# A change to a kernel

A Trainium2 kernel in raw Bass. Each change is traced through the code before it is run; then its result is given, and at the end why.

## The inputs

From the reference program:

~~~python
D_MODEL = 2048
BATCH = 1
SEQ = 256
DEPTH = 1
GDN_HEADS = 8
GDN_HEAD_DIM = 128
GDN_WIDTH = GDN_HEADS * GDN_HEAD_DIM
CONV_WIDTH = 4
GDN_CHUNK = 64
MOBA_HEADS = 8
MOBA_HEAD_DIM = 128
MOBA_WIDTH = MOBA_HEADS * MOBA_HEAD_DIM
MOBA_BLOCK = 256
MOBA_TOPK = 3
MOBA_QCHUNK = 128
NORM_EPS = 1e-6
NEG_INF = -1e30
SPLITS = (3 * GDN_WIDTH, GDN_WIDTH, GDN_HEADS, GDN_HEADS, 3 * MOBA_WIDTH, MOBA_WIDTH, D_MODEL, D_MODEL)
IN_WIDTH = 3 * GDN_WIDTH + GDN_WIDTH + 2 * GDN_HEADS + 3 * MOBA_WIDTH + MOBA_WIDTH + 2 * D_MODEL
D_MIX = D_MODEL
ROPE_THETA = 10000.0
RMS_EPS = 1e-6
NEG_INF_2 = -1e30
TINY = 1e-30
Q_BLOCK = 128
WIDTH_A = D_MIX // 2
HEAD_DIM_A = 128
N_HEADS_A = WIDTH_A // HEAD_DIM_A
N_KV_A = 2
GROUP_A = N_HEADS_A // N_KV_A
KV_A = N_KV_A * HEAD_DIM_A
CMP_BLOCK = 32
CMP_STRIDE = 16
CMP_HIDDEN = 256
SEL_BLOCK = 64
SEL_TOPK = 16
SEL_Q_CHUNK = 32
WIN_A = 512
FORCE_SCORE = 1e4
WIDTH_B = D_MIX - WIDTH_A
HEAD_DIM_B = 64
N_HEADS_B = WIDTH_B // HEAD_DIM_B
def setup_inputs(seed=0):
    out = dict(first_inputs(seed))
    for name, value in second_inputs(seed + 1).items():
        if name != "x":
            out[name + "_2"] = value
    return out
def setup_inputs(seed=0):
    import zlib
    import numpy as np
    out = dict(_drawn_inputs(seed))
    spreads = {}
    factors = {'cmp_k_w1_2': 3.62,
     'cmp_k_w2_2': 3.755,
     'cmp_k_pos_2': 8.0,
     'cmp_v_pos_2': 7.268,
     'sinks_2': 33.8,
     'norm_g_2': 8.0,
     'final_g_2': 32.793}
    for name, (base, spread) in spreads.items():
        noise = np.random.default_rng([zlib.crc32(name.encode()), seed]).standard_normal(out[name].shape)
        drawn = base * np.exp(spread * noise) if base else spread * noise
        out[name] = __import__('jax').numpy.asarray(drawn.astype(out[name].dtype))
    for name, factor in factors.items():
        out[name] = (out[name] * factor).astype(out[name].dtype)
    return out
~~~

## The kernel

This version passes the check below. Parts that the changes do not touch are left out, as marked.

~~~python
from contextlib import ExitStack
import numpy as np
import concourse.bass as bass
from concourse import mybir
F32 = mybir.dt.float32
F32R = mybir.dt.float32r
ALU = mybir.AluOpType
ACT = mybir.ActivationFunctionType
AXX = mybir.AxisListType.X
P = 128
SEQ = 256
NT = SEQ // P
D = 2048
KT = D // P
HEADS = 8
QUAD = 4
COLS = 512
PIECE_KT = 2
GDN_W = 1024
CONV = 4
# ... lines 21 to 44 left out
    def event(self, *key):
        self.n += self.step
        assert key not in self.seen, (self.name, key)
        self.seen[key] = self.n
        return self.sem, self.step
    def after(self, *key):
        if self.known is None:
            return self.sem, 1
        return self.sem, self.known[key]
# ... lines 54 to 59 left out
def groups():
# ... lines 61 to 68 left out
    for h in range(2):
        for n, part in enumerate("qk"):
# ... lines 71 to 79 left out
    for h in range(2):
        for n, part in enumerate("qk"):
# ... lines 82 to 118 left out
PIECES = []
END = {}
for _g, _group in enumerate(GROUPS):
    _own = [(_g, _k, _n, _i == 0, _i == len(_group.runs) - 1) for _i, (_k, _n) in enumerate(_group.runs)]
    if _group.kind == "cmp":
        _first = next(_m for _m, _piece in enumerate(PIECES) if GROUPS[_piece[0]].name == ("qb", 0))
        _turn = CMP_RUN + CMP_EVERY
        _first += CMP_EVERY + (0 if _group.name[1] == "k" else len(_own) // CMP_RUN * _turn)
        for _i, _piece in enumerate(_own):
# ... lines 128 to 130 left out
for _no, _piece in enumerate(PIECES):
    if _piece[4]:
        END[GROUPS[_piece[0]].name] = _no
TICKS = len(PIECES)
FULL = [_no for _no, _piece in enumerate(PIECES) if GROUPS[_piece[0]].kind != "cmp"]
FULL += range(TICKS, TICKS + 40)
LAST = 40
# ... lines 138 to 148 left out
    if tick == 0 or tick >= TICKS or tick not in FULL or tick == FINAL - 2 or -3 <= tick - BORDER <= 4:
        return None
    no = FULL[FULL.index(tick) + AHEAD]
    return no if no < TICKS else None
def conv_end(part, h):
    return END[("conv", part, h) if (part, h) == ("v", 1) else ("conv", part, h, 1)]
def plan():
    steps = [[] for _ in range(TICKS + LAST)]
    def at(tick, *step):
        steps[tick].append(step)
    for n in range(3, KT // 2):
        at(n - 2, "x_flip", n)
    for n in range(4):
        at((4, 5, 6, 6)[n], "sq1", n)
    at(6, "small_rows")
    at(7, "norm1")
    at(8, "r1_diag")
    at(10, "r1_row")
# ... lines 167 to 179 stand in the diff
        for part in "qk":
            for n in range(2):
                c = END[("conv", part, h, n)]
                at(c + 1, "raw_out", part, h, n)
                at(c + 2, "conv", part, h, n)
            at(c + 4, "conv_silu", part, h)
            at(c + 5, "conv_back", part, h)
            at(c + 7, "token_out", part, h)
        c = conv_end("v", h)
        if h == 0:
            at(END[("conv", "v", 0, 0)] + 1, "v_raw", 0, 0)
        at(c + 1, "v_raw", h, 1)
        at(c + 1, "v_shift", h)
        for n, later in enumerate(V_TICKS[h]):
            at(c + later, "v_tap", h, n)
        at(c + later + 1, "v_silu", h)
        at(c + later + 2 + h, "v_out", h)
    at(c + later + 1, "inv_zero")
    base = conv_end("v", 1) + 8
# ... lines 199 to 207 left out
    for h in range(2):
        for t in range(NT):
            s = base + 4 * h + 2 * t
            for n, step in enumerate(("lift", "pair_y", "pair_t", "join_y", "join_t")):
# ... lines 212 to 222 left out
    at(conv_end("v", 1) + 5, "z_norm", 0)
    at(conv_end("v", 1) + 25, "z_norm", 1)
# ... lines 225 to 248 left out
    for tick, ahead in ((-3, (-1, 1)), (-2, (0, 2)), (-1, (3,)), (0, (4,))):
        for n in ahead:
            if n == 4:
                at(c, "y_last", 1)
                at(c, "h2_hi", 1, 0)
                at(c, "h2_lo", 1, 0)
                at(c, "residual", 0, 1)
            at(c + tick, "split", c + n)
            if n == 3:
                at(c - 1, "h2_hi", 0, 0)
    at(c - 2, "y_last", 0)
# ... lines 260 to 266 left out
    at(c + 2, "h2_hi", 0, 1)
# ... lines 268 to 271 left out
    at(c + 2, "h2_hi", 1, 1)
# ... lines 273 to 276 left out
    at(c + 3, "split", c + 5)
    at(c + 3, "sq2", 0)
    at(c + 4, "h2_rows", 2)
    for t in range(NT):
        at(c + 4, "residual", 3, t)
    at(c + 4, "split", c + 6)
    at(c + 5, "sq2", 1)
    for t in range(NT):
        at(c + 5, "h2_flip", 3, t)
    at(c + 6, "h2_rows", 3)
    at(c + 6, "sq2", 2)
    at(c + 6, "sq2", 3)
# ... lines 289 to 318 left out
    for n, part in enumerate("kv"):
# ... lines 320 to 325 left out
    for m, name in enumerate((("zb", 0), ("zb", 1), ("za", 0), ("za", 1))):
# ... lines 327 to 335 left out
    at(FINAL - 3, "split", FINAL)
    at(FINAL - 2, "tail", 0)
    at(FINAL, "tail", 1)
    for tick in steps:
        tick.sort(key=lambda step: (step[0], step[-1]) not in (("att", 1), ("att", 2), ("catt", 2)))
    return steps
# ... lines 342 to 366 left out
def build(nc, known, ins, out):
    ctx = ExitStack()
    with ctx:
# ... lines 370 to 376 left out
        ctx.enter_context(nc.sbuf_tensor("arena", [P, (end - start) // 4 - 16], F32))
# ... lines 378 to 403 left out
        r1_row = place("r1_row", [P, SEQ], F32)
# ... lines 405 to 416 left out
        beta, g, gcum, ngcum, eg = (bit(NT * HEADS) for _ in range(5))
        k_v, k_low, k_beg = (bit(NT * HEADS) for _ in range(3))
# ... lines 419 to 424 left out
        cmx, cden, crden = bit(NT * HEADS), bit(NT * HEADS), bit(NT * HEADS)
        def tiles(ap, n):
            return ap.rearrange("p (t n) -> p t n", n=n)
        cursor[0] += (start - cursor[0]) % PHASE
        R0 = cursor[0]
        def arena(name, shape, dtype, kb):
            size = int(np.prod(shape[1:])) * 4
            assert R0 + kb * 1024 + size <= end, (name, kb, size, end - R0)
            return place(name, shape, dtype, R0 + int(kb * 1024))
        q_t = arena("q_t", [P, HEADS, SEQ], F32, 0)
        k_t = arena("k_t", [P, HEADS, SEQ], F32, 8)
        oa_hi = arena("oa_hi", [P, HEADS, SEQ], F32R, 0)
        oa_lo = arena("oa_lo", [P, HEADS, SEQ], F32R, 8)
        k_tok = arena("k_tok", [P, NT, HEADS, P], F32, 16)
        v_tok = arena("v_tok", [P, NT, HEADS, P], F32, 24)
        inv_t = arena("inv_t", [P, HEADS, NT, P], F32, 32)
        attn_t = arena("attn_t", [P, HEADS, NT, P], F32, 40)
# ... lines 442 to 447 stand in the diff
        small_block = arena("small_block", [2 * NT * 4 * QUAD, BLOCK, BLOCK], F32, 100)
        small_term = arena("small_term", [2 * NT * 4 * QUAD, BLOCK * BLOCK // 4], F32, 104)
        delta_u, delta_s, delta_r = (arena(f"delta_{n}", [P, QUAD, P], F32, 100 + 2 * i) for i, n in enumerate("usr"))
        delta_sq = arena("delta_sq", [P, NT, QUAD, P], F32, 100)
        raw = arena("raw", [P, QUAD, SEQ], F32, 48)
        cv = arena("cv", [P, QUAD, SEQ], F32, 52)
        v_late = [arena("v_raw", [P, NT, COLS], F32, 80)]
        v_late += [arena(f"v_late{j}", [P, NT, COLS], F32, kb) for j, kb in ((1, 32), (2, 36), (3, 84))]
        v_rows = arena("v_rows", [P, 2, CONV, COLS], F32, 64)
        sq = arena("sq", [P, NT, QUAD, P], F32, 60)
        x_in = arena("x_in", [P, NT, D], F32, 48)
        norm_rows = arena("norm_rows", [KT, P], F32, 64)
        norm_col = arena("norm_col", [P, KT], F32, 72)
        mzs = arena("mzs", [P, NT, HEADS, P], F32, 56)
        m_t = {"q": arena("mq_t", [P, HEADS, SEQ], F32, 64), "k": arena("mk_t", [P, HEADS, SEQ], F32, 72)}
        ob_hi = arena("ob_hi", [P, HEADS, SEQ], F32R, 64)
        ob_lo = arena("ob_lo", [P, HEADS, SEQ], F32R, 72)
# ... lines 465 to 485 left out
        kt2 = {n: arena(f"{n}_t", [P, 2, SEQ], F32, 8 + 2 * i) for i, n in enumerate(("kc", "vc", "ks", "kw"))}
        v2 = {n: arena(f"{n}_tok", [P, NT, 2, P], F32, 48 + 2 * i) for i, n in enumerate(("vs", "vw"))}
        kb_t = arena("kb_t", [P, 2, SEQ], F32, 52)
        vb = arena("vb", [P, NT, 2, 64], F32, 56)
        hs = {p: arena(f"hs_{p}", [P, 2, 2 * CMP_PAD], F32, 57 + 0.5 * i) for i, p in enumerate("kv")}
# ... lines 491 to 497 left out
        blk = {p: arena(f"blk_{p}", [P, CMP_L, 32], F32, 16 + 4 * i) for i, p in enumerate("kv")}
# ... lines 499 to 508 left out
        aux = ctx.enter_context(nc.psum_tensor("aux", [P, AUX, COLS], F32))
        block_scratch = [nc.dram_tensor(f"{n}_scratch", [4, NT, HEADS, BLOCK, BLOCK], F32, kind="Internal").ap()
                         for n in ("block", "solved")]
        g_scratch, k_scratch = (nc.dram_tensor(f"{n}_row_scratch", [NT * HEADS, P], F32, kind="Internal").ap()
# ... lines 513 to 532 left out
        pe_did = signal("pe_did")
        act_did = signal("act_did")
        dve_did = signal("dve_did")
        pool_did = signal("pool_did")
# ... lines 537 to 540 left out
        g_away, g_back = signal("g_away", 16), signal("g_back", 16)
        k_away, k_back = ([signal(f"k_{n}{h}", 16) for h in range(2)] for n in ("away", "back"))
# ... lines 543 to 603 left out
        def piece_source(no, col=None, cols=None):
            g, k0, n, _, _ = PIECES[no]
# ... lines 606 to 609 left out
            return w[k0 * P:(k0 + n) * P, col:col + cols].rearrange("(k p) c -> p k c", p=P)
# ... lines 611 to 622 left out
        def _(sp):
# ... lines 624 to 654 left out
            for n, (to, source) in enumerate(loads):
# ... lines 656 to 683 left out
                            P)).then_inc(*v_rows_ready[h].event(j))
                if 0 <= no - TABLES < len(tables):
                    to, source = tables[no - TABLES]
                    sp.dma_start(to, source).then_inc(*block2_rows.event(no - TABLES))
            store = out[0].rearrange("(t p) d -> p t d", p=P)
            for t in range(NT):
                for m in range(2):
                    cols = slice(m * COLS, (m + 1) * COLS)
                    sp.wait_ge(*dve_did.after("finish", t, m))
                    sp.dma_start(store[:, t, cols], y3[:, t, cols]).then_inc(*stored.event(t, m))
            sp.wait_ge(*stored.after(NT - 1, 1))
            sp.wait_ge(*stored_half.after(NT - 1))
        @block.gpsimd
        def _(pool):
            n_chain = [0]
            def link(ins_):
                n_chain[0] += 1
# ... lines 701 to 706 stand in the diff
                pool.memset(v_late_[j][0:CONV, 0], 0.0).then_inc(*pool_did.event("v_zero", j))
            def root(dst, src, scale, key):
                n = dst.shape[-1]
                link(pool.tensor_scalar(dst, src, scale, EPS, ALU.mult, ALU.add))
                pool.tensor_tensor(dst, dst, half[:, 0:n], ALU.pow).then_inc(*pool_did.event(*key))
            def norm1():
                pool.wait_ge(*dve_did.after("sum1"))
                root(r1, tot, 1.0 / D, ("r1",))
            def token_out(part, h):
                if part == "q":
                    pool.wait_ge(*dve_did.after("ssq", "q", h))
                    pool.tensor_scalar(q_eps[h], q_ssq[h], EPS / SCALE ** 2, EPS * EPS / SCALE ** 2, ALU.mult,
                                       ALU.add).then_inc(*pool_did.event("q_eps", h))
                if part == "k":
                    pool.wait_ge(*dve_did.after("ssq", "k", h))
                    root(k_r[h], k_ssq[h], 1.0, ("k_r", h))
# ... lines 723 to 728 stand in the diff
                link(pool.tensor_tensor(low, by_v, r, ALU.mult))
                link(pool.tensor_tensor(by_beg, low, tiles(eg, HEADS)[:, :, quad(h)], ALU.mult))
                pool.tensor_scalar(low, low, -1.0, None, ALU.mult).then_inc(*pool_did.event("k_scale", h))
            def blocks_away(h, t):
                pool.wait_ge(*dve_did.after("tri", h, t))
                for b in range(4):
# ... lines 735 to 743 stand in the diff
                t, first = n // 2, n % 2 * QUAD
                pool.dma_start(g_row[:, t, first:first + QUAD].rearrange("p h c -> p (h c)"),
                               g_scratch[4 * n:4 * n + 4].rearrange("n p -> (n p)").partition_broadcast(P)).then_inc(
# ... lines 747 to 757 stand in the diff
                pool.wait_ge(*dve_did.after("v_tap", 0, 6))
                row = slice(t * HEADS + h * QUAD, t * HEADS + (h + 1) * QUAD)
                pool.dma_start(k_row[:, t, quad(h)].rearrange("p h c -> p (h c)"),
                               k_scratch[row].rearrange("n p -> (n p)").partition_broadcast(P)).then_inc(
                    *k_back[h].event(t))
            def v_shift(h):
                pool.wait_ge(*act_did.after("v_raw", h, 1))
                pool.wait_ge(*pool_did.after("v_zero", CONV - 1))
                for j in range(1, CONV):
                    if h:
                        pool.wait_ge(*dve_did.after("v_tap", 0, 6))
                    pool.dma_start(v_late[j][j:P], v_late[0][0:P - j]).then_inc(*v_shifted[j].event(h, 0))
                    pool.dma_start(v_late[j][0:j, 1], v_late[0][P - j:P, 0]).then_inc(*v_shifted[j].event(h, 1))
            def inv_zero():
                pool.wait_ge(*dve_did.after("v_tap", 1, 6))
                link(pool.memset(inv_t[:], 0.0))
            def solve():
# ... lines 775 to 792 left out
                last.then_inc(*pool_did.event("solved"))
                pool.wait_ge(*pool_did.after("solved"))
# ... lines 795 to 802 left out
            def delta_norm(h):
                pool.wait_ge(*dve_did.after("delta_ssq", h))
                pool.wait_ge(*pool_did.after("q_eps", h))
                link(pool.tensor_scalar(rnorm, ssq, 1.0 / P, None, ALU.mult))
                link(pool.tensor_tensor(rnorm, rnorm, q_eps[h], ALU.add))
                pool.tensor_tensor(rnorm, rnorm, half[:, 0:NT * QUAD], ALU.pow).then_inc(
                    *pool_did.event("delta_rnorm", h))
# ... lines 810 to 817 left out
            def y_last(t):
# ... lines 819 to 835 left out
            steps = {"token_out": token_out, "k_scale": k_scale, "delta_norm": delta_norm, "branch": branch, "blocks_away": blocks_away,
                     "solve": solve, "v_shift": v_shift, "inv_zero": inv_zero,
                     "g_rows": g_rows, "g_rows_back": g_rows_back, "k_rows": k_rows, "k_rows_back": k_rows_back,
                     "norm1": norm1, "norm2": norm2, "y_last": y_last, "residual": residual, "att": att, "tail": tail_}
            for tick in range(TICKS + LAST):
                for name, *args in PLAN[tick]:
                    if name in steps:
                        steps[name](*args)
        @block.scalar
        def _(act):
            n_chain = [0]
            def link(ins_):
                n_chain[0] += 1
                ins_.then_inc(act_chain, 1)
                act.wait_ge(act_chain, n_chain[0])
            def split(no):
# ... lines 852 to 855 left out
                act.activation(piece_flat(hi_w[slot], no), piece_flat(raw_w[no % RAW_SLOTS], no), ACT.Copy).then_inc(
# ... lines 857 to 861 left out
            def squares(sources, key):
                for m, (source, to) in enumerate(sources):
# ... lines 864 to 868 left out
            def flip(name, n, t):
# ... lines 870 to 873 left out
                    source = y_t[t][:]
                else:
                    act.wait_ge(*flip_filled.after(name, n, t))
                    source = aux[:, b].rearrange("p (k c) -> p k c", k=QUAD)
                act.activation(hi[:, quad(n), t * P:(t + 1) * P], source, ACT.Copy).then_inc(
                    *flip_hi.event(name, n, t))
            def x_hi(k):
                if k == 0:
                    act.wait_ge(*dve_did.after("norm_col"))
                act.wait_ge(*pe_did.after("x_flip", k))
                act.activation(x_split(h_hi, k), x_flipped(k), ACT.Copy, scale=norm_col[:, k:k + 1]).then_inc(
                    *act_did.event("x_hi", k))
            def x_flip(n):
                for k in range(2 * n, 2 * n + 2):
                    x_hi(k)
            def sq1(n):
                t = n % 2
                for m in range(n // 2 * 4, n // 2 * 4 + 4):
# ... lines 892 to 897 stand in the diff
                b3, a3 = tiles(ba, 16)[:, :, 0:HEADS], tiles(sp0, HEADS)
                act.activation(tiles(beta, HEADS), b3, ACT.Exp, scale=-1.0)
                act.activation(nexp, alog_row, ACT.Exp)
                link(act.activation(tiles(sp1, HEADS), a3, ACT.Abs))
                link(act.activation(sp1, sp1, ACT.Exp, scale=-1.0))
                act.activation(sp1, sp1, ACT.Ln, bias=1.0).then_inc(*act_did.event("softplus"))
            def exp_gcum():
                act.wait_ge(*dve_did.after("gcum"))
                act.activation(eg, gcum, ACT.Exp)
                act.activation(tail, tail, ACT.Exp).then_inc(*act_did.event("eg"))
            def raw_out(part, h, s):
                c = END[("conv", part, h, s)]
                act.wait_ge(*used.after(c))
                if (part, h) == ("q", 0):
                    act.wait_ge(*act_did.after("sq1", 3))
                else:
                    act.wait_ge(*dve_did.after("conv", *before_qk(part, h), s))
                    act.wait_ge(*act_did.after("tap", *before_qk(part, h), s))
                act.activation(raw[:, 2 * s:2 * s + 2], pairs_of(c)[:, :, 1], ACT.Copy).then_inc(
                    *act_did.event("half", "conv", part, h, s))
            def m_out(part, h, s):
# ... lines 919 to 923 left out
                act.activation(m_t[part][:, two(h, s)], pairs_of(c)[:, :, 1], ACT.Copy).then_inc(
                    *act_did.event("half", "moba", part, h, s))
            def conv(part, h, n):
# ... lines 927 to 930 left out
                for i in range(2 * n, 2 * n + 2):
                    tap = act.activation(cv[:, i], raw[:, i], ACT.Copy,
# ... lines 933 to 937 left out
            def v_raw(h, s):
# ... lines 939 to 946 left out
                scaled(v_late[0][:, :, cols], acc_of(c)[:, :, 0:width], r1, ACT.Copy, act_did.event("v_raw", h, s))
# ... lines 948 to 951 left out
            def token_out(part, h):
# ... lines 953 to 957 left out
                if part == "k":
                    act.activation(k_tok[:, 0, quad(h)], aux[:, 2].rearrange("p (i c) -> p i c", c=P),
                                   ACT.Copy).then_inc(*act_did.event("k_tok", h))
# ... lines 961 to 973 left out
            def delta(h, n):
                bank_to = {0: (0, delta_u), 1: (1, delta_s), 3: (1, delta_u)}
                if n in bank_to:
# ... lines 977 to 980 left out
                    act.activation(to[:], aux[:, b].rearrange("p (i c) -> p i c", c=P), ACT.Copy).then_inc(
# ... lines 982 to 985 left out
            def z_out(h):
                a = acc_of(END[("z", h)])
                act.wait_ge(*used.after(END[("z", h)]))
                if h == 0:
                    act.wait_ge(*pool_did.after("r1"))
# ... lines 991 to 994 left out
            def m_v_(h):
# ... lines 996 to 999 left out
                for t in range(NT):
                    i = act.activation(m_v[:, t, quad(h)], a[:, t].rearrange("p (i c) -> p i c", c=P), ACT.Copy,
# ... lines 1002 to 1010 left out
            def att(kind, h, t, n):
# ... lines 1012 to 1021 left out
                if n == 3:
# ... lines 1023 to 1028 left out
                    act.activation(att_p[:, 0:t + 1], aux[:, b:b + t + 1], ACT.Copy).then_inc(
# ... lines 1030 to 1043 left out
            def y_last(t):
# ... lines 1045 to 1049 left out
            def h2_hi_pair(k, t):
                for k in (k, k + 1):
                    last = act.activation(h_hi[:, k, t * P:(t + 1) * P], h2_flipped(k, t), ACT.Copy,
                                          scale=norm2_col[:, k:k + 1])
                last.then_inc(*act_did.event("h2_hi", k, t))
            def h2_hi(n, t):
# ... lines 1056 to 1058 left out
            def h2_rows(n):
# ... lines 1060 to 1063 left out
            def sq2(n):
# ... lines 1065 to 1067 left out
                squares([(x2[:, t, cols], sum2[:, t * 4 + n:t * 4 + n + 1]) for t in range(NT)], ("sq2", n))
            def head_gates():
                act.wait_ge(*dve_did.after("rope_read", "kvb", NT - 1))
                act.wait_ge(*pool_did.after("r2"))
# ... lines 1072 to 1075 left out
            def rope(*name):
# ... lines 1077 to 1088 left out
                for t in range(NT):
# ... lines 1090 to 1092 left out
                    i = act.activation(to[:, t], s, ACT.Copy, scale=r2[:, t:t + 1])
                i.then_inc(*act_did.event("values", *name))
            def rope_flip(*name):
                act.wait_ge(*pe_did.after("rope_flip", *name))
                s = aux[:, 0:2].rearrange("p b (i c) -> p (b i) c", c=SEQ)
                if name[0] in ("qa", "qb"):
# ... lines 1099 to 1102 left out
                    i = act.activation(to, s, ACT.Copy)
                elif name[0] == "kcv":
                    act.activation(kt2["kc"][:], s[:, 0:2], ACT.Copy)
                    i = act.activation(kt2["vc"][:], s[:, 2:4], ACT.Copy)
                elif name[0] == "kvb":
                    i = act.activation(kb_t[:], s[:, 0:2], ACT.Copy)
                else:
                    i = act.activation(kt2[name[0][0:2]][:], s[:, 0:2], ACT.Copy)
                i.then_inc(*act_did.event("rope_flip", *name))
            def cmp_rows_(part):
# ... lines 1113 to 1115 left out
                act.activation(cmp_rows[:], aux[:, 3, 0:256], ACT.Copy).then_inc(*act_did.event("cmp_rows", part))
# ... lines 1117 to 1120 left out
            def cmp_out(part):
                act.wait_ge(*pe_did.after("cmp_out", part))
                if part == "k":
                    i = act.activation(ck_t[:], aux[:, 2, 0:2 * CMP_PAD], ACT.Copy)
                else:
                    i = act.activation(cv_tok[:], aux[:, 2, 0:P], ACT.Copy)
                i.then_inc(*act_did.event("cmp_out", part))
            def catt(n):
                if n == 0:
                    act.wait_ge(*pe_did.after("att", "w", 0, 1, 4))
                    act.wait_ge(*pe_did.after("catt", 0))
                    act.activation(cs_t[:], aux[:, 0], ACT.Copy, scale=SCALE).then_inc(*act_did.event("cs_t"))
# ... lines 1133 to 1135 left out
                if n == 3:
                    act.wait_ge(*pe_did.after("catt", 3))
                    act.activation(cp_t[:], aux[:, 2], ACT.Copy).then_inc(*act_did.event("cp"))
# ... lines 1139 to 1152 left out
            def tail_(t):
# ... lines 1154 to 1156 left out
                act.wait_ge(*pool_did.after("r3", t))
                act.wait_ge(*dve_did.after("y3", 3, t))
                y = y3[:, t, D // 2:D]
                act.activation(y, y, ACT.Copy, scale=r3[:, t:t + 1]).then_inc(*act_did.event("finish", t))
                act.wait_ge(*act_did.after("finish", t))
                act.dma_start(out[0].rearrange("(t p) d -> p t d", p=P)[:, t, D // 2:D], y).then_inc(
                    *stored_half.event(t))
            act.dma_start(norm_rows[:], ins["pre_norm_w"][0].rearrange("(k p) -> k p", p=P)).then_inc(*row_ready.event(0))
            act.wait_ge(*pool_did.after("ones"))
            act.activation(junk[:, 0:1], ones[:, 0:1], ACT.Copy).then_inc(*act_did.event("table"))
            act.wait_ge(*act_did.after("table"))
            def early_split(no, k):
                act.wait_ge(*(raw_half if (no, k) == (0, 0) else raw_ready[no]).after(0 if no == 0 else no))
                act.activation(piece_view(hi_w[no], no)[:, k], piece_view(raw_w[no], no)[:, k], ACT.Copy).then_inc(
                    *hi_ready.event(no, k))
            for k in range(PIECE_KT):
                x_hi(k)
                early_split(0, k)
            for no in (1, 2):
# ... lines 1176 to 1182 stand in the diff
                     "m_v": m_v_, "mz_out": mz_out, "att": att, "flip": flip,
                     "gate_out": gate_out, "y_out": y_out, "head_gates": head_gates,
                     "rope": rope, "rope_flip": rope_flip, "cmp_rows": cmp_rows_,
                     "cmp_fold": cmp_fold, "cmp_out": cmp_out, "catt": catt,
                     "z2_out": z2_out, "y2_out": y2_out, "tail": tail_}
            for tick in range(TICKS + LAST):
                if split_at(tick) is not None:
                    split(split_at(tick))
                for name, *args in PLAN[tick]:
                    if name in steps:
                        steps[name](*args)
        @block.vector
        def _(dve):
            n_chain = [0]
            def link(ins_):
                n_chain[0] += 1
                ins_.then_inc(dve_chain, 1)
                dve.wait_ge(dve_chain, n_chain[0])
            def split(no):
# ... lines 1202 to 1219 left out
            def ba_():
                c = END[("conv", "v", 0, 0)]
                dve.wait_ge(*used.after(c))
                dve.wait_ge(*pool_did.after("r1"))
# ... lines 1224 to 1230 left out
            def gates():
                dve.wait_ge(*act_did.after("softplus"))
# ... lines 1233 to 1239 left out
            def gcum_():
                dve.wait_ge(*pe_did.after("gcum"))
                link(dve.tensor_copy(gcum, aux[:, 1, 0:NT * HEADS]))
                dve.tensor_scalar(ngcum, gcum, -1.0, None, ALU.mult)
                dve.tensor_tensor(tail, aux[:, 1, NT * HEADS:NT * HEADS + HEADS], gcum[:, 0:HEADS],
                                  ALU.subtract).then_inc(*dve_did.event("gcum"))
# ... lines 1246 to 1250 left out
            def x_flip(n):
                for k in range(2 * n, 2 * n + 2):
                    x_lo(k)
            def norm1():
                dve.wait_ge(*act_did.after("sq1", 3))
                dve.tensor_reduce(tot, tiles(sum1, 4), AXX, ALU.add).then_inc(*dve_did.event("sum1"))
            def small_rows():
                dve.wait_ge(*pe_did.after("small_rows"))
                dve.tensor_copy(conv_w[:].rearrange("p j i -> p (j i)"), aux[:, 0, 0:CONV * 24])
                dve.tensor_copy(pos["k"][:], aux[:, 1, 0:CMP_L])
                dve.tensor_copy(pos["v"][:], aux[:, 1, CMP_L:2 * CMP_L]).then_inc(*dve_did.event("small_rows"))
            def r1_diag_():
                dve.wait_ge(*pool_did.after("r1"))
# ... lines 1264 to 1266 left out
            def r1_row_():
                dve.wait_ge(*pe_did.after("r1_row"))
                dve.tensor_copy(r1_row[:], aux[:, 2, 0:SEQ]).then_inc(*dve_did.event("r1_row"))
# ... lines 1270 to 1274 left out
            def raw_out(part, h, s):
                to = raw[:, 2 * s:2 * s + 2]
                sum_pairs(to, ("conv", part, h, s), ("raw_sum", part, h, s))
                if (part, h, s) == ("q", 0, 0):
                    dve.wait_ge(*dve_did.after("r1_row"))
                dve.tensor_tensor(to, to, over_heads(r1_row[:], 2), ALU.mult).then_inc(
                    *dve_did.event("raw_out", part, h, s))
            def m_out(part, h, s):
# ... lines 1283 to 1285 left out
                dve.tensor_tensor(to, to, over_heads(r1_row[:], 2), ALU.mult).then_inc(*dve_did.event(*key))
# ... lines 1287 to 1297 left out
            def v_tap(h, n):
                v = v_tok[:, :, quad(h)].rearrange("p t i c -> p t (i c)")
                j = (0, 3, 3, 1, 1, 2, 2)[n]
                row = over_heads(v_rows[:, h, CONV - 1 - j], NT)
                if n == 0:
                    dve.wait_ge(*act_did.after("v_raw", h, 1))
                    dve.wait_ge(*v_rows_ready[h].after(CONV - 1))
                    last = dve.tensor_tensor(v, v_late[0][:], row, ALU.mult)
                elif n % 2:
                    dve.wait_ge(*v_shifted[j].after(h, 1))
                    last = dve.tensor_tensor(v_late[j][:], v_late[j][:], row, ALU.mult)
# ... lines 1309 to 1312 left out
            def v_out(h):
                dve.wait_ge(*act_did.after("v_silu", h))
                dve.wait_ge(*pool_did.after("k_scale", h))
# ... lines 1316 to 1324 left out
            def tri(h, t):
# ... lines 1326 to 1334 left out
                if t == 0:
                    dve.wait_ge(*pool_did.after("k_scale", h))
                dve.tensor_tensor(attn_t[:, quad(h), t], aux[:, 2].rearrange("p (i c) -> p i c", c=P), low_t[h][t][:],
                                  ALU.mult)
                for i in range(QUAD):
                    o = t * HEADS + h * QUAD + i
                    last = dve.scalar_tensor_tensor(c["wide"][:, i], aux[:, 1, i * P:(i + 1) * P], k_low[:, o:o + 1],
# ... lines 1342 to 1401 left out
            def delta_gate(h):
                dve.wait_ge(*pool_did.after("delta_rnorm", h))
# ... lines 1404 to 1506 left out
            def y_last(t):
# ... lines 1508 to 1514 left out
            def residual(n, t):
                dve.wait_ge(*pool_did.after("ry", t))
# ... lines 1517 to 1520 left out
            def h2_lo_pair(k, t):
                dve.wait_ge(*act_did.after("h2_hi", k + 1, t))
# ... lines 1523 to 1529 left out
            def h2_rows(n):
# ... lines 1531 to 1537 left out
            def norm2():
                dve.wait_ge(*act_did.after("sq2", 3))
                dve.tensor_reduce(tot, tiles(sum2, 4), AXX, ALU.add).then_inc(*dve_did.event("sum2"))
            def rope_tables():
                dve.wait_ge(*pool_did.after("r2"))
# ... lines 1543 to 1638 left out
            def tail_(t):
# ... lines 1640 to 1652 left out
                dve.wait_ge(*pool_did.after("r3", t))
# ... lines 1654 to 1668 left out
            for no in (1, 2):
                x_flip(no)
                for k in range(PIECE_KT):
                    early_split(no, k)
            steps = {"x_flip": x_flip, "norm1": norm1, "r1_diag": r1_diag_, "small_rows": small_rows,
                     "norm2": norm2, "ba": ba_, "gates": gates,
                     "gcum": gcum_, "r1_row": r1_row_, "raw_out": raw_out, "m_out": m_out, "conv": conv,
# ... lines 1676 to 1679 left out
                     "branch": branch, "y_out": y_out, "y_last": y_last, "y_rest": y_rest, "residual": residual, "h2_lo": h2_lo, "h2_rows": h2_rows, "split": split,
                     "norm2_col": norm2_col_, "rope_tables": rope_tables, "rope": rope,
                     "blocks": blocks, "catt": catt, "y_gate": y_gate, "y2_out": y2_out, "tail": tail_}
            for tick in range(TICKS + LAST):
                if split_at(tick) is not None:
                    split(split_at(tick))
                for name, *args in PLAN[tick]:
                    if name in steps:
                        steps[name](*args)
        @block.tensor
        def _(pe):
            held = {b: () for b in range(AUX)}
            def take(b, *readers):
                for s, *key in held[b]:
                    pe.wait_ge(*s.after(*key))
                held[b] = readers
            def turn(to, source):
                return pe.transpose(to, source, ident[0:source.shape[0], 0:source.shape[0]])
# ... lines 1698 to 1734 left out
            def half_products(no, t):
                g_, k0, n, first, last = PIECES[no]
# ... lines 1737 to 1741 left out
                if group.lhs != "h2" and (group.lhs, k0 // 4) not in filled:
                    filled.add((group.lhs, k0 // 4))
                    for t_ in range(NT):
                        pe.wait_ge(*flip_lo.after(group.lhs, k0 // 4, t_))
                pe.wait_ge(*lo_ready.after(no))
                for k in range(n):
                    if group.lhs == "h2":
                        h2_split(k0 + k, t)
                    at = (slice(None), k0 + k, slice(t * P, (t + 1) * P))
                    for m, (x, w) in enumerate(((x_hi, hi), (x_hi, lo), (x_lo, hi))):
# ... lines 1752 to 1759 left out
            def products(no):
                g_, k0, n, first, last = PIECES[no]
# ... lines 1762 to 1765 left out
                if group.kind == "cmp":
                    if first:
                        take(3, (act_did, "cmp_rows", group.name[1]))
# ... lines 1769 to 1771 left out
                    for k in range(n):
                        i = pe.matmul(aux[32 * k:32 * (k + 1), 3, 0:256], blk[group.name[1]][:, k0 + k], w[:, k],
# ... lines 1774 to 1780 left out
                for k in range(k0, k0 + n):
# ... lines 1782 to 1793 left out
                if group.kind == "pairs":
                    for c in range(2):
                        for k in range(n):
                            cols, x = slice(c * P, (c + 1) * P), h_both[:, :, k0 + k]
# ... lines 1798 to 1803 left out
                for t in range(NT):
                    for k in range(n):
                        at = (slice(None), k0 + k, slice(t * P, (t + 1) * P))
                        for m, (x, w) in enumerate(((x_hi, hi), (x_hi, lo), (x_lo, hi))):
# ... lines 1808 to 1810 left out
            def flip(name, n, t):
                b = flip_bank(name, n, t)
                if gated_flip(name, n):
                    take(b, (dve_did, "y_t", n, t))
                else:
                    take(b, (flip_hi, name, n, t), (flip_lo, name, n, t))
# ... lines 1817 to 1827 left out
                for i in range(QUAD):
                    last = turn(aux[:, b, i * P:(i + 1) * P], s[:, i * P:(i + 1) * P])
                last.then_inc(*flip_filled.event(name, n, t))
            def h2_flip(n, t):
                pe.wait_ge(*dve_did.after("x2", n, t))
                for k in range(4 * n, 4 * n + 4):
                    if k % 2 == 0:
                        take(2 * (n if n < 2 else t) + k // 2 % 2, (dve_did, "h2_lo", k + 1, t))
                    last = turn(h2_flipped(k, t), x2[:, t, k * P:(k + 1) * P])
                last.then_inc(*pe_did.event("h2_flip", n, t))
            def norm2_col_():
                take(0, (dve_did, "norm2_col"))
                pe.wait_ge(*norm2_ready.after(0))
                turn(aux[:, 0, 0:KT], norm2_rows[:]).then_inc(*pe_did.event("norm2_col"))
            def x_flip(n):
                pe.wait_ge(*x_ready[n].after(0))
                for k in range(2 * n, 2 * n + 2):
                    take(k % AUX, (dve_did, "x_lo", k))
# ... lines 1846 to 1851 stand in the diff
                pe.wait_ge(*pool_did.after("ones"))
                pe.matmul(aux[:, 1, 0:NT * HEADS], upto[:], g, start=True, stop=True)
                pe.matmul(aux[:, 1, NT * HEADS:NT * HEADS + HEADS], ones[:], g[:, 0:HEADS], start=True,
                          stop=True).then_inc(*pe_did.event("gcum"))
            def conv_back(part, h):
                reader = {"q": (act_did, "sq", "q", h), "k": (act_did, "k_tok", h)}
                for b in (2, 3):
                    take(b, reader[part])
                pe.wait_ge(*act_did.after("silu", part, h))
                for t in range(NT):
                    for i in range(QUAD):
                        last = turn(aux[:, 2 + t, i * P:(i + 1) * P], silu_of(part, h)[:, i, t * P:(t + 1) * P])
                last.then_inc(*pe_did.event("conv_back", part, h))
            def gram(h, t):
                take(1, (dve_did, "tri_turned", h, t))
                take(2, (dve_did, "tri", h, t))
                for part in "qk":
                    pe.wait_ge(*act_did.after("silu", part, h))
# ... lines 1870 to 1874 left out
            def pair_y(h, t):
                for m in range(2):
                    take(m, (dve_did, "pair_y", h, t))
# ... lines 1878 to 1883 left out
            def pair_t(h, t):
                for m in range(2):
                    take(2 + m, (dve_did, "pair_t", h, t))
# ... lines 1887 to 1896 left out
            def join_y(h, t):
                take(2, (dve_did, "join_y", h, t))
# ... lines 1899 to 1903 left out
            def join_t(h, t):
                take(0, (dve_did, "join_t", h, t))
# ... lines 1906 to 1910 left out
            def delta(h, n):
                readers = {0: [(0, act_did, 0)], 1: [(1, act_did, 1), (2, dve_did, 1)],
                           2: [(3, dve_did, 2), (0, dve_did, 2)], 3: [(1, act_did, 3)], 4: [(2, dve_did, 4)]}
                for b, s, m in readers[n]:
                    take(b, (s, "delta", h, m))
# ... lines 1916 to 1940 left out
            def att(kind, h, t, n):
                k = (t + 1) * P
                tok = slice(t * P, (t + 1) * P)
                if n == 0:
                    for b in range(2):
                        take(b, (dve_did, "max", kind, h, t))
# ... lines 1947 to 1967 left out
                elif n == 3:
                    for b in range(t + 1):
                        take(att_bank(kind) + b, (act_did, "att_p", kind, h, t))
                    pe.wait_ge(*act_did.after("exp", kind, h, t))
                    for b in range(t + 1):
                        for i in range(QUAD):
                            o = i * k + b * P
                            last = turn(aux[:, att_bank(kind) + b, i * P:(i + 1) * P], att_s[:, o:o + P])
                elif n == 4:
                    take(2, (flip_source, "ob", h, t) if kind == "m" else (dve_did, "att", kind, h, t))
# ... lines 1978 to 1998 left out
            def rope_flip(*name):
                for b in (0, 1):
                    take(b, (act_did, "rope_flip", *name))
# ... lines 2002 to 2005 left out
                for i in range(2 if name[0] in ("ksv", "kwv", "kvb") else QUAD):
                    for t in range(NT):
                        o = i % 2 * SEQ + t * P
                        last = turn(aux[:, i // 2, o:o + P], rot[2][:, t, i * P:(i + 1) * P])
                last.then_inc(*pe_did.event("rope_flip", *name))
            def cmp_fold(part):
                take(2, (act_did, "hs", part))
# ... lines 2013 to 2017 left out
            def cmp_out(part):
                take(2, (act_did, "cmp_out", part))
# ... lines 2020 to 2031 left out
            def catt(n):
                if n == 0:
                    take(0, (act_did, "cs_t"))
# ... lines 2035 to 2042 left out
                elif n == 1:
                    take(1, (dve_did, "cmax"))
                    pe.wait_ge(*act_did.after("cs_t"))
                    for i in range(QUAD):
                        last = turn(aux[:, 1, i * P:(i + 1) * P], cs_t[:, i * P:(i + 1) * P])
                elif n == 3:
                    take(2, (act_did, "cp"))
                    pe.wait_ge(*dve_did.after("cprob"))
                    for i in range(QUAD):
                        last = turn(aux[:, 2, i * P:(i + 1) * P], cs[:, i * P:(i + 1) * P])
                elif n == 4:
                    for b in range(AUX):
                        take(b, (dve_did, "catt", b // 2))
# ... lines 2056 to 2065 left out
            def r1_row_():
                take(2, (dve_did, "r1_row"))
                pe.wait_ge(*dve_did.after("r1_diag"))
                pe.wait_ge(*pool_did.after("ones"))
                pe.matmul(aux[:, 2, 0:SEQ], ones[:], r1_diag[:].rearrange("p t c -> p (t c)"), start=True,
                          stop=True).then_inc(*pe_did.event("r1_row"))
            def small_rows():
                for b in (0, 1):
                    take(b, (dve_did, "small_rows"))
                pe.wait_ge(*rows_ready.after(2))
                turn(aux[:, 0, 0:96], rows_in[0:96, 0])
                turn(aux[:, 1, 0:64], rows_in[0:64, 1]).then_inc(*pe_did.event("small_rows"))
# ... lines 2078 to 2080 left out
            def early_products(no):
                hi, lo = (piece_view(w[no], no) for w in (hi_w, lo_w))
                for k in range(PIECE_KT):
                    row = no * PIECE_KT + k
                    pe.wait_ge(*act_did.after("x_hi", row))
                    pe.wait_ge(*hi_ready.after(no, k))
                    for m, (x, w) in enumerate(((h_hi, hi), (h_lo, hi), (h_hi, lo))):
                        if m == 1:
                            pe.wait_ge(*dve_did.after("x_lo", row))
                        if m == 2:
                            pe.wait_ge(*(lo_ready.after(no) if k else dve_did.after("lo_half", no)))
                        for t in range(NT):
                            i = pe.matmul(acc[:, 0, t], x[:, row, t * P:(t + 1) * P], w[:, k],
                                          start=row == 0 and m == 0, stop=False)
                    if row == 0:
                        x_flip(1)
                i.then_inc(*used.event(no))
                if no == 0:
                    x_flip(2)
            pe.wait_ge(*pool_did.after("ones"))
            warm(6)
            pe.wait_ge(*ident_ready.after(0))
            take(3, (dve_did, "norm_col"))
            pe.wait_ge(*row_ready.after(0))
# ... lines 2105 to 2111 stand in the diff
                     "att": att, "flip": flip, "rope_flip": rope_flip,
                     "cmp_fold": cmp_fold, "cmp_out": cmp_out, "catt": catt}
            for tick in range(TICKS + LAST):
                if tick - BORDER in HALVES:
                    for ahead, t in HALVES[tick - BORDER]:
                        half_products(BORDER + ahead, t)
                elif tick - FINAL in TAIL:
                    for ahead, t in TAIL[tick - FINAL]:
                        half_products(FINAL + ahead, t)
                elif tick < 3:
                    early_products(tick)
                elif tick < TICKS:
                    products(tick)
                for name, *args in PLAN[tick]:
                    if name in steps:
                        steps[name](*args)
        return {"signals": {n: s.seen for n, s in signals.items()}}
INPUTS = ["x", "pre_norm_w", "w_in", "conv_w", "a_log", "dt_bias", "gdn_norm_w", "w_branch_a", "w_branch_b", "w_out",
# ... lines 2130 to 2145 left out
~~~

## The check

Each version is built for the chip and then run in the instruction-level simulator with its race detector on. The run must end, and the outputs must be finite and agree with the reference within bounds. A version can fail by a data race, a semaphore race, a deadlock, NaN or inf, wrong values, a read of memory that it has not written, or a refusal by the build. The simulator fills memory that was never written with NaN and refuses most reads of bytes that still belong to an earlier tile. The race detector takes semaphore waits and drains, with what follows from them, as order. Queue order serves between TensorE's matmuls and transposes, except in the row-tile case below; on another engine it does not order a compute instruction's write after an earlier compute instruction's read, whatever the distance. It also counts as data races, when nothing orders them, two engines on one PSUM bank and 32-partition quadrant, reads included; two matmuls from different row tiles of one tiling mode into one bank and quadrant; and two Pool instructions in which different Q7 cores both read or both write the same 16 partitions, the cores being counted from each operand's start partition. A wait on an engine's compute instruction covers its earlier compute instructions. Most reads of SBUF or PSUM bytes last written under another tensor's name are refused, padding included.

## Change 1, to the kernel above

~~~diff
--- before.py
+++ after.py
@@ -167,13 +167,15 @@
     at(10, "z_out", 0)
     for n, step in enumerate(("ba", "softplus", "gates", "gcum", "exp_gcum")):
         at(END[("conv", "v", 0, 0)] + 1 + n, step)
-    at(conv_end("v", 0) + 2, "g_rows")
+    at(conv_end("v", 0) + 2, "turn_rows", "g")
+    at(conv_end("v", 0) + 3, "g_rows")
     for n in range(4):
         at(conv_end("v", 0) + 8 + 2 * n, "g_rows_back", n, conv_end("v", 0) + 8 + 2 * n)
     for h in range(2):
         at(conv_end("k", h) + (13, 8)[h], "k_scale", h)
     for h, (away, back) in enumerate(((16, 22), (2, 9))):
-        at(conv_end("v", h) + away, "k_rows", h, conv_end("v", h) + away)
+        at(conv_end("v", h) + away, "turn_rows", f"k{h}")
+        at(conv_end("v", h) + away + 1, "k_rows", h, conv_end("v", h) + away + 1)
         for t in range(NT):
             at(conv_end("v", h) + back + t, "k_rows_back", h, t, conv_end("v", h) + back + t)
     for h in range(2):
@@ -442,6 +444,7 @@
         chain = [{n: arena(f"{n}{t}", [P, QUAD, P], F32, 48 + 8 * t + 2 * i)
                   for i, n in enumerate(("low_m", "inv", "wide"))} for t in range(NT)]
         g_row = arena("g_row", [P, NT, HEADS, P], F32, 100)
+        turned = {n: arena(f"turned_{n}", [NT * HEADS, P], F32, 46 + 0.5 * i) for i, n in enumerate(("g", "k0", "k1"))}
         k_row = arena("k_row", [P, NT, HEADS, P], F32, 64)
         low_t = [[arena(f"low_t{h}{t}", [P, QUAD, P], F32, (54 + 8 * t, 96 + 2 * t)[h]) for t in range(NT)]
                  for h in range(2)]
@@ -701,6 +704,7 @@
                 ins_.then_inc(pool_chain, 1)
                 pool.wait_ge(pool_chain, n_chain[0])
             link(pool.memset(half[:], -0.5))
+            link(pool.memset(k_low, 0.0))
             pool.memset(ones[:], 1.0).then_inc(*pool_did.event("ones"))
             v_late_ = {j: v_late[j] for j in range(1, CONV)}
             for j in v_late_:
@@ -723,6 +727,8 @@
             def k_scale(h):
                 pool.wait_ge(*act_did.after("eg"))
                 pool.wait_ge(*pool_did.after("k_r", h))
+                if h:
+                    pool.wait_ge(*pe_did.after("turn_rows", "k0"))
                 r = tiles(k_r[h], QUAD)
                 by_v, low, by_beg = (tiles(x, HEADS)[:, :, quad(h)] for x in (k_v, k_low, k_beg))
                 link(pool.tensor_tensor(by_v, tiles(beta, HEADS)[:, :, quad(h)], r, ALU.mult))
@@ -735,9 +741,8 @@
                     pool.dma_start(block_scratch[0][b, t, quad(h)].rearrange("i r c -> r i c"),
                                    diagonal_block(chain[t]["wide"], b)).then_inc(*blocks_out[h][t].event(b))
             def g_rows():
-                pool.wait_ge(*dve_did.after("gcum"))
-                pool.dma_start(g_scratch.rearrange("n p -> p n"), gcum, allow_slow_non_contiguous=True).then_inc(
-                    *g_away.event(0))
+                pool.wait_ge(*act_did.after("turn_rows", "g"))
+                pool.dma_start(g_scratch, turned["g"][:]).then_inc(*g_away.event(0))
             def g_rows_back(n, no):
                 pool.wait_ge(*lo_ready.after(no))
                 pool.wait_ge(*g_away.after(0))
@@ -747,11 +752,10 @@
                     *g_back.event(n))
             def k_rows(h, no):
                 pool.wait_ge(*lo_ready.after(no))
-                pool.wait_ge(*pool_did.after("k_scale", h))
+                pool.wait_ge(*act_did.after("turn_rows", f"k{h}"))
                 for t in range(NT):
                     row = slice(t * HEADS + h * QUAD, t * HEADS + (h + 1) * QUAD)
-                    pool.dma_start(k_scratch[row].rearrange("n p -> p n"), k_low[:, row],
-                                   allow_slow_non_contiguous=True).then_inc(*k_away[h].event(t))
+                    pool.dma_start(k_scratch[row], turned[f"k{h}"][row]).then_inc(*k_away[h].event(t))
             def k_rows_back(h, t, no):
                 pool.wait_ge(*lo_ready.after(no))
                 pool.wait_ge(*k_away[h].after(NT - 1))
@@ -892,6 +896,10 @@
                     act.wait_ge(*x_ready[m].after(0))
                 squares([(x_in[:, t, c * COLS:(c + 1) * COLS], sum1[:, t * 4 + c:t * 4 + c + 1])
                          for c in range(n // 2 * 2, n // 2 * 2 + 2)], ("sq1", n))
+            def turn_rows(name):
+                act.wait_ge(*pe_did.after("turn_rows", name))
+                act.activation(turned[name][:], aux[0:NT * HEADS, 0, 0:P], ACT.Copy).then_inc(
+                    *act_did.event("turn_rows", name))
             def softplus():
                 act.wait_ge(*dve_did.after("ba"))
                 act.wait_ge(*const_ready.after(2))
@@ -1176,7 +1184,7 @@
                 x_flip(no)
                 for k in range(PIECE_KT):
                     early_split(no, k)
-            steps = {"x_flip": x_flip, "sq1": sq1, "softplus": softplus, "exp_gcum": exp_gcum, "sq2": sq2, "split": split, "y_last": y_last, "h2_hi": h2_hi, "h2_rows": h2_rows,
+            steps = {"x_flip": x_flip, "sq1": sq1, "softplus": softplus, "turn_rows": turn_rows, "exp_gcum": exp_gcum, "sq2": sq2, "split": split, "y_last": y_last, "h2_hi": h2_hi, "h2_rows": h2_rows,
                      "raw_out": raw_out, "m_out": m_out, "conv": conv, "conv_silu": conv_silu, "v_raw": v_raw, "v_silu": v_silu,
                      "token_out": token_out, "decay": decay,
                      "delta": delta, "delta_norm": delta_norm, "z_out": z_out,
@@ -1846,6 +1854,14 @@
                     for t in range(NT):
                         last = turn(x_flipped(k)[:, t], x_in[:, t, k * P:(k + 1) * P])
                     last.then_inc(*pe_did.event("x_flip", k))
+            def turn_rows(name):
+                take(0, (act_did, "turn_rows", name))
+                if name == "g":
+                    pe.wait_ge(*dve_did.after("gcum"))
+                else:
+                    pe.wait_ge(*pool_did.after("k_scale", int(name[1])))
+                turn(aux[0:NT * HEADS, 0, 0:P], gcum if name == "g" else k_low).then_inc(
+                    *pe_did.event("turn_rows", name))
             def gcum_():
                 take(1, (dve_did, "gcum"))
                 pe.wait_ge(*dve_did.after("g"))
@@ -2105,7 +2121,7 @@
             turn(aux[:, 3, 0:KT], norm_rows[:]).then_inc(*pe_did.event("norm_col"))
             x_flip(0)
             warm(2)
-            steps = {"small_rows": small_rows, "gcum": gcum_, "r1_row": r1_row_, "x_flip": x_flip,
+            steps = {"small_rows": small_rows, "gcum": gcum_, "turn_rows": turn_rows, "r1_row": r1_row_, "x_flip": x_flip,
                      "conv_back": conv_back, "h2_flip": h2_flip, "norm2_col": norm2_col_,
                      "gram": gram, "pair_y": pair_y, "pair_t": pair_t,
                      "join_y": join_y, "join_t": join_t, "delta": delta,
~~~

### Trace

1. The hunks, in order.
   - Plan: `turn_rows "g"` is added at conv_end(v,0)+2 and `g_rows` moves to +3. `turn_rows k{h}` is added at conv_end(v,h)+(16, 2), and `k_rows` moves one tick later with its piece number.
   - Arena: three `turned_*` tensors, [16,128] F32, at 46, 46.5 and 47 KiB.
   - Pool start: a linked memset of `k_low`.
   - `k_scale`: for h=1, a wait on PE `turn_rows k0`.
   - `g_rows` and `k_rows`: DMAs now read `turned`, and the waits become ACT `turn_rows`.
   - ACT: `turn_rows` copies `aux[0:16, 0, 0:128]` to `turned`.
   - PE: `turn_rows` transposes into bank 0.
   - Both step tables gain the name.

2. Legality of the transpose. `turn(to, source)` uses `ident[0:source.shape[0], ...]`. The source `gcum` or `k_low` has 128 partitions and NT*HEADS = 16 columns, so the output is 16 partitions by 128 columns of fp32, 512 B of one 2 KiB bank. ACT reads PSUM and writes SBUF, and both are allowed. The DMAs take SBUF partitions and DRAM rows only. The operands are legal.

3. Do the rows keep their meaning? Formerly `k_scratch[row]` received `k_low[:, row]` transposed. Now turned[n,p] = k_low[p,n], and `turned[f"k{h}"][row]` goes to `k_scratch[row]`. For h=1, t=0 the row slice is 4:8, and for t=1 it is 12:16. For g, all 16 rows go to `g_scratch` [16,128]. The contents are the same.

4. Is anything unwritten read? `turn_rows k0` reads all 16 columns of `k_low`, but `k_scale(0)` writes only columns 0-3 and 8-11. The rest would be NaN; the read itself would also touch unwritten bytes. `link(pool.memset(k_low, 0.0))` writes them first. Its chain wait precedes the later `k_scale`, whose event PE awaits. Closed. `gcum` is written whole by `link(dve.tensor_copy(gcum, ...))` before the "gcum" event.

5. Does `k_scale(1)` overwrite columns 4-7 and 12-15 while PE reads them for k0? `pool.wait_ge(*pe_did.after("turn_rows", "k0"))` stands before its writes. The read for k1 waits on `("k_scale", 1)`, whose final instruction follows the linked ones. Closed in both directions.

6. Can that new wait close a cycle? PE reaches k0 at conv_end(v,0)+16 and needs `k_scale(0)`, planned at conv_end(k,0)+13. Pool issues `k_scale(0)` before `k_scale(1)`. The group order is in left-out lines. `at(END[("conv", "v", 0, 0)] + 1 + n, step)` puts `eg`, which `k_scale(0)` needs, after the v group starts, consistent with the order q, k, v per half. With eight pieces per 512 columns, conv_end(k,1) is about conv_end(v,0)+16 and `k_scale(1)` comes about tick +24, after +16. No cycle shows. For k1, `k_scale(1)` falls about conv_end(v,1) and the turn at +2.

7. The g chain. PE `gcum` is the fourth step of the five-step list, at END(v,0,0)+4. The turn is at END(v,0,1)+2, later if the second v group has four pieces. ACT then copies, Pool waits for `("turn_rows", "g")`, issues the DMA with `g_away`, and `g_rows_back` still waits for `g_away`. Dropping the Pool wait on `dve_did "gcum"` loses nothing printed: the ACT event follows PE, which follows DVE.

8. Bank 0. `take(0, (act_did, "turn_rows", name))` waits for the earlier holder's readers and leaves the ACT copy as the new reader. Printed later users, such as `pair_y` with `take(m, ...)`, `join_t` and `delta`, take the bank first. Could two turns collide? The second `take(0)` waits for the first ACT copy. `gcum_` uses bank 1 and `conv_back` banks 2 and 3. ACT in `turn_rows` waits for PE, so the PE write and ACT read never meet in the quadrant. Closed for every printed user.

9. The event counts. `act_did` and `pe_did` gain one event per name, each issued in its own engine's order with distinct keys g, k0, k1. `k_away[h]` still gets two increments of 16, and `k_rows_back` waits for event NT-1, the full 32, so both DMAs have landed. `lo_ready.after(no)` gets `no` one higher, equal to the new tick; these pieces lie before the cmp pieces, so the key is expected to exist.

10. Aliasing in the arena. `attn_t` is [P,8,2,128] F32 at 40 KiB, 8 KiB, so 40 to 48. `turned_g` covers 46-46.5, which is head 6, t=0; `turned_k0` 46.5-47 is head 6, t=1; `turned_k1` 47-47.5 is head 7, t=0. The first h pass, `tri(0,t)`, writes heads 0-3 only, 40-44. `v_late` at 32 and 36 ends at 40, and `raw` and `x_in` begin at 48. So the only printed later owner is `tri(1,t)`.

11. Does `tri(1,0)`, writing `attn_t[:, quad(1), 0]`, come after the DMAs that read `turned_k1`? The DMAs are issued at conv_end(v,1)+3 and their completion reaches Pool through `k_away[1]` in `k_rows_back` at +9. The printed wait in `tri` is `pool_did.after("k_scale", h)`, which precedes the DMAs and does not order them. Other waits of `tri` are left out (lines 1326 to 1334), as are the ticks of `gram`, `tri` and the readers of `k_back`. `chain[t]["wide"]` is shared by both halves, so `tri(1,0)` must follow the `blocks_out[0][0]` DMA; if Pool queues that after `k_rows_back(1, ·)`, the order holds, and a wait on `k_back[1]` would hold it too. The printed lines neither supply nor deny it.

12. The other two reads there: `turned_g` is read by a DMA whose `g_away` gates every `g_back`, and `turned_k0` by two whose `k_away[0]` gates `k_back[0]`. The first half's decay and row scaling need these rows, and the second half's `tri` follows the first's on DVE, so these two are likely ordered. Later `attn_t` reads follow a full DVE rewrite of all partitions, so names stay consistent.

13. Weighing. Data, initialisation, bank use and event counts close. The riskiest access is the `turned_k1` read beside `tri(1,0)`; a fault there would be a data race. Its closing line would be a wait on `k_back[1]` or on a Pool DMA queued after `k_rows_back(1, ·)`, which is left out. No printed line shows a failure, so a pass is forecast with moderate confidence.

Verdict before the run: it passes the check (chance of passing: 58 in 100).

### Result

The version passed the check.

## Why change 1 passed

A near version produced NaN or inf:

~~~text
NonfiniteError: aux has 1024 nan elements, 50%
~~~

From that version to this one:

~~~diff
--- before.py
+++ after.py
@@ -705,4 +705,5 @@
                 pool.wait_ge(pool_chain, n_chain[0])
             link(pool.memset(half[:], -0.5))
+            link(pool.memset(k_low, 0.0))
             pool.memset(ones[:], 1.0).then_inc(*pool_did.event("ones"))
             v_late_ = {j: v_late[j] for j in range(1, CONV)}
@@ -727,4 +728,6 @@
                 pool.wait_ge(*act_did.after("eg"))
                 pool.wait_ge(*pool_did.after("k_r", h))
+                if h:
+                    pool.wait_ge(*pe_did.after("turn_rows", "k0"))
                 r = tiles(k_r[h], QUAD)
                 by_v, low, by_beg = (tiles(x, HEADS)[:, :, quad(h)] for x in (k_v, k_low, k_beg))
~~~

The riskiest place is the transpose for `k0`. `turn_rows` hands all 16 columns of `k_low` to `turn(aux[0:NT * HEADS, 0, 0:P], ...)`, but `k_scale(0)` writes only `quad(0)`, columns 0-3 and 8-11. Columns 4-7 and 12-15 belong to `k_scale(1)`, which is planned later. `link(pool.memset(k_low, 0.0))` gives them a finite value, and the `("k_scale", 0)` event that PE awaits comes after it on Pool.

The near version lacks that memset. Its message, "aux has 1024 nan elements, 50%", fits: the output is 16 x 128 = 2048 elements, and the 8 unwritten columns become 8 rows of 128, which is 1024. The message does not name the instruction, but the count and `aux` point to this transpose. The deciding rule comes from the check: memory never written holds NaN.

The other added lines make `k_scale(1)` wait for `("turn_rows", "k0")`, because the full-width read now also covers the columns that `k_scale(1)` writes. Without that wait, PE's read would still be ordered before Pool's write if `k_rows(0)`, which waits for the ACT copy of `k0`, comes before `k_scale(1)` on Pool; that depends on the group order, which is left out. No separate run isolates it. Before the change, the DMA read `k_low[:, row]`, only the four columns just written for that half, so neither line was needed.

On a chip. No chip run of this version is shown, and a pass in the simulator leaves that open.

The trace in hindsight. Step 4 decided it: it named the unwritten columns of `k_low` and the memset that fills them; step 5 closed the related overwrite. Steps 6 and 7 used a guess at group order and piece counts, and steps 9 and 11 rested on left-out lines. The pass settles, for the simulator, the doubts about the `turned_k1` read beside `tri(1,0)` and about a cycle through the new wait.

To carry over. When a per-half column read becomes one full-width transpose, check that every column is written before the first read, and that the later half's writer waits for that read.
